# A change to a kernel

A Trainium2 kernel in raw Bass. Each change is traced through the code before it is run; then its result is given, and at the end why.

## The inputs

From the reference program:

~~~python
D_MODEL = 1024
BATCH = 1
SEQ = 1024
DEPTH = 1
D_POOL = D_MODEL
POOL_WINDOWS = (2, 4, 8, 16)
POOL_GROUPS = len(POOL_WINDOWS)
POOL_GROUP_WIDTH = D_POOL // POOL_GROUPS
D_SSM = D_MODEL
SSM_GROUP = 16
SSM_GROUPS = D_SSM // SSM_GROUP
SSM_STATE = 64
DT_MIN = 1e-3
DT_MAX = 1e-1
RMS_EPS = 1e-6
IN_SPLITS = (D_POOL, 2 * D_POOL, 2 * D_POOL + D_SSM, 2 * D_POOL + 2 * D_SSM,
             2 * D_POOL + 2 * D_SSM + D_MODEL)
IN_COLS = 2 * D_POOL + 2 * D_SSM + 2 * D_MODEL
kernel_name = 'hybrid_pool_s5_gated_block'
_drawn_inputs = setup_inputs
def setup_inputs(seed: int = 0) -> dict:
    key = jax.random.key(seed)
    ks = jax.random.split(key, 24)
    f32 = jnp.float32
    def nrm(k, shape, s):
        return jax.random.normal(k, shape, f32) * s
    G, P, H = SSM_GROUPS, SSM_STATE, SSM_GROUP
    n_idx = jnp.arange(P, dtype=f32)
    return {
        'x': nrm(ks[0], (BATCH, SEQ, D_MODEL), 1.0),
        'c': nrm(ks[1], (BATCH, D_MODEL), 1.0),
        'w_ada': nrm(ks[2], (DEPTH, D_MODEL, 3 * D_MODEL), 0.5 * D_MODEL ** -0.5),
        'b_ada': nrm(ks[3], (DEPTH, 3 * D_MODEL), 0.02),
        'norm_pre': 1.0 + nrm(ks[4], (DEPTH, D_MODEL), 0.02),
        'norm_post': 1.0 + nrm(ks[5], (DEPTH, D_MODEL), 0.02),
        'w_in': nrm(ks[6], (DEPTH, D_MODEL, IN_COLS), D_MODEL ** -0.5),
        'pool_w': nrm(ks[7], (DEPTH, POOL_GROUPS, POOL_GROUP_WIDTH, POOL_GROUP_WIDTH),
                      POOL_GROUP_WIDTH ** -0.5),
        'pool_scale': 1.0 + nrm(ks[8], (DEPTH, D_POOL), 0.02),
        'ssm_a_re': -0.5 + nrm(ks[9], (DEPTH, G, P), 0.01),
        'ssm_a_im': math.pi * n_idx + nrm(ks[10], (DEPTH, G, P), 0.01),
        'ssm_log_dt': jax.random.uniform(ks[11], (DEPTH, G), f32,
                                         math.log(DT_MIN), math.log(DT_MAX)),
        'ssm_b_re': nrm(ks[12], (DEPTH, G, P, H), (2 * H) ** -0.5),
        'ssm_b_im': nrm(ks[13], (DEPTH, G, P, H), (2 * H) ** -0.5),
        'ssm_c_re': nrm(ks[14], (DEPTH, G, H, P), P ** -0.5),
        'ssm_c_im': nrm(ks[15], (DEPTH, G, H, P), P ** -0.5),
        'ssm_d': nrm(ks[16], (DEPTH, G, H), 0.5),
        'glu_w': nrm(ks[17], (DEPTH, D_SSM, D_SSM), D_SSM ** -0.5),
        'glu_b': nrm(ks[18], (DEPTH, D_SSM), 0.02),
        'w_branch_pool': nrm(ks[19], (DEPTH, D_POOL, D_MODEL), D_POOL ** -0.5),
        'w_branch_ssm': nrm(ks[20], (DEPTH, D_SSM, D_MODEL), D_SSM ** -0.5),
        'w_out': nrm(ks[21], (DEPTH, D_MODEL, D_MODEL), D_MODEL ** -0.5),
    }
def setup_inputs(seed=0):
    import zlib
    import numpy as np
    out = dict(_drawn_inputs(seed))
    spreads = {}
    factors = {'norm_pre': 6.655,
     'norm_post': 22.46,
     'pool_scale': 25.821,
     'ssm_a_re': 64.0,
     'ssm_a_im': 43.256,
     'ssm_log_dt': 50.68,
     'ssm_b_re': 61.04,
     'ssm_b_im': 61.2,
     'ssm_c_re': 59.496,
     'ssm_c_im': 61.12,
     'glu_w': 6.216,
     'glu_b': 64.0}
    for name, (base, spread) in spreads.items():
        noise = np.random.default_rng([zlib.crc32(name.encode()), seed]).standard_normal(out[name].shape)
        drawn = base * np.exp(spread * noise) if base else spread * noise
        out[name] = __import__('jax').numpy.asarray(drawn.astype(out[name].dtype))
    for name, factor in factors.items():
        out[name] = (out[name] * factor).astype(out[name].dtype)
    return out
~~~

## The kernel

This version passes the check below. Parts that the changes do not touch are left out, as marked.

~~~python
from contextlib import ExitStack
import concourse.bass as bass
from concourse import mybir
from concourse.alu_op_type import AluOpType as ALU
ACT = mybir.ActivationFunctionType
F32 = mybir.dt.float32
F32R = mybir.dt.float32r
I32 = mybir.dt.int32
P = 128
D = 1024
KT = D // P
SEQ = 1024
CH = 8
NC = SEQ // CH
HALF = 512
G = 64
SG = 16
NS = 64
GB = P // SG
# ... lines 20 to 27 left out
for a in range(0, KT, 2):
    HOST += [("up", a), ("zp", a), ("us", a + 1), ("up", a + 1), ("zp", a + 1), ("us", a + 2) if a < 6 else ("gs", 4)]
HOST += [("gs", 5)]
for a in range(0, KT, 2):
    HOST += [("gp", a), ("bp", a), ("gp", a + 1), ("ga", a), ("ga", a + 1), ("bp", a + 1)]
for a in range(KT):
    HOST += [("zs", a), ("gl", a)]
HOST += [("gs", 6), ("gs", 7)] + [("bs", n) for n in range(KT)]
FIRST = [("gs", n) for n in range(KT)] + [("zs", 0)]
PAIRS = [("us", a) for a in range(0, KT, 2)] + [("gp", a) for a in range(0, KT, 2)] + [("zs", a) for a in (1, 3, 5)]
NP = len(PAIRS)
USES, JOBS = list(FIRST), list(FIRST)
for m in range(KT):
    USES += [("up", m), ("zp", m)]
    JOBS += [("up", m)] + ([("pp", m - 2), ("pp", m - 1)] if m in (2, 4, 6) else []) + [("zp", m)]
# ... lines 43 to 56 stand in the diff
S_ORDER = [(j, i) for j in range(NP) for i in (P1, P2, P6, P5, P7, P4, P3)]
S_POS = {u: n for n, u in enumerate(S_ORDER)}
RING, BANKS = 8, 5
ADDS = {P6: 1, P2: 2, P7: 3, P4: 5, P5: 6, P3: 7}
# ... lines 61 to 69 left out
def previous(p):
    if p == 4:
        return JOB[USES[0]]
# ... lines 73 to 87 left out
        self.eng, self.sem, self.k = eng, sem, 0
# ... lines 89 to 96 left out
def build(nc, x, c_d, cols_d, consts_d, a_re_d, a_im_d, log_dt_d, bc_d, w_ada_d, wstream_d, pool_d, w_out_d, out):
    ctx = ExitStack()
    with ctx:
        def sem(name):
            return ctx.enter_context(nc.semaphore(name))
        def psum(name):
            return ctx.enter_context(nc.psum_tensor(name, [P, 2 * HALF], F32))
        cur = [-(-nc.sbuf_base // 64) * 64]
        def at(name, shape, offset, dt=F32):
            return nc.alloc_sbuf_tensor_at(name, shape, dt, offset=offset)
# ... lines 107 to 128 left out
        gt = [new(f"gt{s}", [P, SEQ]) for s in range(2)]
# ... lines 130 to 135 left out
        cur[0] = a_at + 24 * TILE
        def hb(q, k):
            return bop[:, 2 * (k // 4):2 * (k // 4) + 2, q, k % 4, :]
        def halves(ap):
            return ap.rearrange("p (f m) -> p f m", f=2)
# ... lines 141 to 155 left out
        y_raw = at("y_raw", big, b_at)
# ... lines 157 to 198 left out
        y_act = ssm("y_act", [P, GB, NC])
# ... lines 200 to 220 left out
        r8 = new("r8", [P, KT, GB])
        stat = new("stat", [P, 6, 8])
        ones = at("ones", [P, P], cur[0])
# ... lines 224 to 229 stand in the diff
        npre, b_ada = cols[:, 0:8], cols[:, 8:32]
        npost, pscale, glu_b = cols[:, 32:40], cols[:, 40:48], cols[:, 48:56]
        ident = consts[:, 0:128]
# ... lines 233 to 242 stand in the diff
        coef_d = scratch("coef_d", [KT, P, GB * CF])
        b12_d = scratch("b12_d", [4, P, HALF])
        win_d = scratch("win_d", [KT, P, SEQ])
        wout_d = scratch("wout_d", [KT, P, SEQ])
        cos_d = scratch("cos_d", [KT // 2, P, SEQ])
        sin_d = scratch("sin_d", [KT // 2, P, SEQ])
        k_d = scratch("k_d", [KT, SG, GB, CH, SG])
        u_d = scratch("u_d", [KT, P, SEQ])
        y_d = scratch("y_d", [KT, P, SEQ])
        yp_d = scratch("yp_d", [KT, P, SEQ])
        m1_d = scratch("m1_d", [KT, P, SEQ])
        gs_d = scratch("gs_d", [KT, P, SEQ])
        gp_d = scratch("gp_d", [KT, P, SEQ])
        zs_d = scratch("zs_d", [KT, P, SEQ])
        pair_d = {"us": u_d, "gp": gp_d, "zs": zs_d}
        def two(name):
            return [sem(name + "0"), sem(name + "1")]
        small_in = sem("small_in")
        ada_in = [sem(f"ada_in{q}") for q in range(KT)]
# ... lines 262 to 268 stand in the diff
        x_sums, x_var, x_root, x_scaled = sem("x_sums"), sem("x_var"), sem("x_root"), sem("x_scaled")
        h_ready, h_done = sem("h_ready"), sem("h_done")
        b12_stored, b12_in, b12_hi, b12_lo = (sem("b12_stored"), sem("b12_in"), sem("b12_hi"),
# ... lines 272 to 277 left out
        pair_in = two("pair_in")
        pair_sum, pair_hi, pair_lo = sem("pair_sum"), sem("pair_hi"), sem("pair_lo")
        st_done, copied, added, func_done = sem("st_done"), sem("copied"), sem("added"), sem("func_done")
        pair_stored = two("pair_stored")
# ... lines 282 to 287 left out
        win_in, wout_in, taps_in, tables_in, u_loaded = (sem("win_in"), sem("wout_in"), sem("taps_in"),
                                                         two("tables_in"), two("u_loaded"))
# ... lines 290 to 292 left out
        y_done, y_taken, y_stored = sem("y_done"), sem("y_taken"), sem("y_stored")
        pw_in, pw_hi_done, pw_ready = sem("pw_in"), sem("pw_hi_done"), sem("pw_ready")
        pooled, pool_hi_done, pool_lo_done = sem("pooled"), sem("pool_hi_done"), sem("pool_lo_done")
        yp_stored = two("yp_stored")
        gs_stored = two("gs_stored")
        zs_stored = sem("zs_stored")
        y_loaded = sem("y_loaded")
        m1_stored = two("m1_stored")
        in_hi_done, in_lo_done = sem("in_hi_done"), sem("in_lo_done")
# ... lines 302 to 308 stand in the diff
        o_sums, o_var, o_root, o_ready = sem("o_sums"), sem("o_var"), sem("o_root"), sem("o_ready")
        out_stored = two("out_stored")
        block = ctx.enter_context(nc.Block())
# ... lines 312 to 320 stand in the diff
            tt, stt, ts = nc.vector.tensor_tensor, nc.vector.scalar_tensor_tensor, nc.vector.tensor_scalar
            var, root, r, t = stat[:, 1, cols_], stat[:, 2, cols_], stat[:, 3, cols_], stat[:, 4, cols_]
            steps.do(nc.vector.reciprocal(r, root))
            steps.do(tt(t, r, r, ALU.mult))
            steps.do(stt(t, t, -0.5, var, ALU.mult, ALU.mult))
            steps.do(stt(t, t, 1.5, r, ALU.add, ALU.mult))
# ... lines 327 to 378 left out
        def exp(steps, out_, in_, width):
            do = steps.do
            tt, stt, ts = nc.vector.tensor_tensor, nc.vector.scalar_tensor_tensor, nc.vector.tensor_scalar
# ... lines 382 to 406 left out
        def reduced_angles(steps):
            do, stt = steps.do, nc.vector.scalar_tensor_tensor
# ... lines 409 to 417 left out
        def sine(steps):
            do = steps.do
            tt, stt, ts = nc.vector.tensor_tensor, nc.vector.scalar_tensor_tensor, nc.vector.tensor_scalar
# ... lines 421 to 427 left out
        def cos_sin(steps):
            do = steps.do
            tt, stt, ts = nc.vector.tensor_tensor, nc.vector.scalar_tensor_tensor, nc.vector.tensor_scalar
# ... lines 431 to 516 left out
        def _(sp):
            def load_w(p):
                if p >= 2:
                    sp.wait_ge(raw_free[p % 2], p // 2)
                sp.dma_start(raw[p % 2][:, :, :], wstream_d[HOST.index(USES[p])]).then_inc(raw_in[p % 2], 16)
# ... lines 522 to 524 left out
            def load_pair(j):
# ... lines 526 to 532 left out
                kind, a = PAIRS[j]
# ... lines 534 to 569 left out
            def load_cfp(e):
                for q in range(2):
                    half_p = slice(NS * q, NS * q + NS)
                    sp.dma_start((cfp if e == 0 else cfp_a)[half_p, :, :], coef_d[2 * e + q][half_p, :].rearrange("p (g f) -> p g f", f=CF)[:, :, IO:CF]).then_inc(cfp_in, 16)
            def made(chunk):
                kind, b = chunk
# ... lines 576 to 586 left out
                else:
# ... lines 588 to 590 left out
                    for j in range(CH):
                        sp.dma_start(k_d[b][:, :, j, :], ks[SG * j:SG * j + SG, :, :]).then_inc(k_stored, 16)
                    if b + 1 < KT:
                        load_cf(b + 1)
            def store_pair(j):
                kind, a = PAIRS[j]
# ... lines 597 to 600 left out
                sp.dma_start(pair_d[kind][a], gt[j % 2][:, :]).then_inc(pair_stored[j % 2], 16)
                sp.dma_start(pair_d[kind][a + 1], rt[j % 2][:, :]).then_inc(pair_stored[j % 2], 16)
# ... lines 603 to 609 left out
            sp.wait_ge(job_out[slot(("zs", 0))], evicted(("zs", 0)))
            sp.dma_start(zs_d[0], gt[0][:, :]).then_inc(zs_stored, 16)
            for j in range(NP):
# ... lines 613 to 618 left out
                if j == NP - 1:
# ... lines 620 to 627 left out
                    for p in (len(FIRST), len(FIRST) + 1):
                        sp.dma_start(raw[p % 2][:, :, :], wstream_d[HOST.index(USES[p])]).then_inc(raw_in[p % 2], 16)
# ... lines 630 to 635 left out
            def load_u(b):
                src = u_d[b].rearrange("(g h) (t c) -> t h g c", h=SG, t=CH)
                for t in range(CH):
                    sp.dma_start(u_in[b % 2][SG * t:SG * t + SG, :, :], src[t]).then_inc(u_loaded[b % 2], 16)
            def load_wout(b):
                sp.dma_start(wout[:, :, :, :].rearrange("p g t h -> p (g t h)"), wout_d[b]).then_inc(wout_in, 16)
            def load_taps(b):
                for t in range(CH):
                    sp.dma_start(taps[SG * t:SG * t + SG, :, 0:CH - t, :], k_d[b][:, :, t:CH, :]).then_inc(taps_in, 16)
            def load_tables(b):
                src = slice(NS * (b % 2), NS * (b % 2) + NS)
                for dst, table in ((cos_t[b % 2], cos_d[b // 2]), (sin_t[b % 2], sin_d[b // 2])):
                    for r in range(2):
# ... lines 649 to 659 stand in the diff
            load_wout(0)
            pair_read(NP - 1)
            for s in range(2):
# ... lines 663 to 679 stand in the diff
                if not last:
                    load_win(m + 1)
                if m:
# ... lines 683 to 685 left out
                    if not last:
                        load_u(m + 1)
# ... lines 688 to 697 stand in the diff
                if m + 2 < KT:
                    sp.wait_ge(cos_stored, 16 * (m // 2 + 2))
# ... lines 700 to 705 stand in the diff
                sp.dma_start(yp_in[n], yp_d[n]).then_inc(tile_in[n], 16)
            for n in range(FROM_TILE):
                if n == 3:
                    sp.wait_ge(y_done, KT - 1)
                    sp.wait_ge(sq_ready, KT - 1)
                load_yp(n)
# ... lines 712 to 723 stand in the diff
            sp.wait_ge(job_out[slot(("pp", 7))], evicted(("pp", 7)))
            load_gp(0)
            load_w(p + 3)
            sp.wait_ge(y_stored, 16 * CH * KT)
            sp.wait_ge(in_lo_done, KT)
            sp.wait_ge(zs_stored, 32)
# ... lines 730 to 743 stand in the diff
                if n + 1 < KT:
                    load_gp(n + 1)
# ... lines 746 to 752 stand in the diff
                sp.wait_ge(gated, KT - 1 + n)
                sp.dma_start(gt[n][:, :], gs_d[n]).then_inc(g_in[n], 16)
            for n in range(KT):
                sp.wait_ge(in_lo_done, 2 * KT + n + 1)
                sp.dma_start(wo_raw[:, n, :], w_out_d[n * P:n * P + P, :]).then_inc(tile_in[n], 16)
            for n in range(KT):
                if n + 3 < KT:
                    load_w(USE["bs", n + 3])
                sp.wait_ge(m_lo_done, n + 1)
                if n + 2 < KT:
                    sp.dma_start(rt[n % 2][:, :], m1_d[n + 2]).then_inc(reload_in[n % 2], 16)
                    sp.dma_start(gt[n % 2][:, :], gs_d[n + 2]).then_inc(g_in[n % 2], 16)
# ... lines 765 to 779 left out
        def _(act):
            fn = nc.scalar.activation
            def split_hi(p):
                act.wait_ge(raw_in[p % 2], 16 * (p // 2) + 16)
                if previous(p) is not None:
                    act.wait_ge(mm_done, previous(p) + 1)
                fn((wx_hi if p == 2 else w_hi[p % 2])[:, :, :], raw[p % 2][:, :, :], ACT.Copy).then_inc(hi_done, 1)
            act.wait_ge(c_in, 16)
            fn(silu_row[:, :], silu_row[:, :], ACT.Silu).then_inc(silu_ready, 1)
            act.wait_ge(small_in, 16 * 5)
            fn(glub[:, :], glu_b, ACT.Copy, scale=0.5)
            for half_ in range(2):
                for t in range(4 * half_, 4 * half_ + 4):
# ... lines 793 to 795 left out
                    fn(gt[t % 2][:, :], x_tok[:, t, :], ACT.Square, accum_out=stat[:, 0, t:t + 1]).then_inc(x_sums, 1)
                act.wait_ge(x_var, half_ + 1)
                cols4 = slice(4 * half_, 4 * half_ + 4)
                fn(stat[:, 2, cols4], stat[:, 1, cols4], ACT.Sqrt).then_inc(x_root, 1)
            split_hi(0)
            split_hi(1)
            for k in range(KT):
# ... lines 803 to 807 left out
                fn(hb(0, k), halves(h_full[k][:, :]), ACT.Copy).then_inc(h_hi_done, 1)
            split_hi(2)
            act.wait_ge(h_done, KT)
            def evac(u, dst, func, **kw):
                act.wait_ge(mm_done, JOB[u] + 1)
# ... lines 813 to 815 left out
                fn(dst, src, func, **kw).then_inc(job_out[slot(u)], 1)
            def t_high(k):
                act.wait_ge(b12_stored, 16 * 4)
                act.wait_ge(t_made, 4 * k + 4)
                fn(t_hi[:, k, :, :], t_f[:, k, :, :], ACT.Copy).then_inc(t_hi_done, 1)
# ... lines 821 to 835 left out
            def pair_high(j, i):
# ... lines 837 to 842 left out
                if o >= RING:
                    act.wait_ge(st_done, S_POS[divmod(o - RING, 7)] + 1)
                elif o >= 4:
                    act.wait_ge(mm_done, JOB[FIRST[-1 if o < 6 else -2]] + 1)
# ... lines 847 to 850 left out
                fn(r_hi[o % RING // 4][:, o % 4, :].rearrange("p (k m) -> p k m", m=P), src, ACT.Copy).then_inc(pair_hi, 1)
            def copy_p1(j):
# ... lines 853 to 857 left out
                act.wait_ge(st_done, S_POS[j, P1] + 1)
                fn(gt[j % 2][:, 0:HALF], banks[S_POS[j, P1] % BANKS], ACT.Copy).then_inc(copied, 1)
            def prep_out(chunk):
# ... lines 861 to 866 left out
                fn(win_new[:, :, :].rearrange("p g q -> p (g q)"), psa[:, :], ACT.Copy).then_inc(win_ready, 1)
                act.wait_ge(a_done, b + 1)
                act.wait_ge(k_stored, 16 * CH * b)
                fn(ks[:, :, :].rearrange("p g h -> p (g h)"), psb[:, 0:P], ACT.Copy).then_inc(k_taken, 1)
# ... lines 871 to 879 left out
            for j in range(NP):
                kind, a = PAIRS[j]
# ... lines 882 to 894 left out
                else:
                    act.wait_ge(b12_in, 16 * 4)
                    fn(bop[:, 1, 0, :, :], b12[:, :, :], ACT.Copy).then_inc(b12_hi, 1)
                    act.wait_ge(st_done, S_POS[j, P7] + 1)
# ... lines 899 to 901 left out
                if kind != "us":
                    func, scale = (ACT.Tanh, 0.5) if kind == "gp" else (ACT.Silu, 1.0)
                    act.wait_ge(added, 7 * j + 6)
                    fn(rt[j % 2][:, :], rt[j % 2][:, :], func, scale=scale).then_inc(func_done, 1)
                    act.wait_ge(added, 7 * j + 7)
                    fn(gt[j % 2][:, :], gt[j % 2][:, :], func, scale=scale).then_inc(func_done, 1)
            def swap_x(m):
# ... lines 909 to 911 left out
                fn(sw2[0:NS, :], psa[NS:P, :], ACT.Copy)
                fn(sw2[NS:P, :], psa[0:NS, :], ACT.Copy, scale=-1.0).then_inc(swapped, 1)
            def swap_z(m):
                act.wait_ge(z_ready, m + 1)
                fn(sw[0:NS, :, :], st[NS:P, :, :], ACT.Copy)
                fn(sw[NS:P, :, :], st[0:NS, :, :], ACT.Copy, scale=-1.0).then_inc(swapped, 1)
            def y_out(m):
# ... lines 919 to 924 stand in the diff
                if i and m % 2 == 0:
                    act.wait_ge(mm_done, JOB["pp", m - 1] + 1)
                fn(pool_hi[:, m % 2, :].rearrange("p (t c) -> p t c", c=NC), by_residue(pb if i % 2 == 0 else pa),
                   ACT.Copy).then_inc(pool_hi_done, 1)
            act.wait_ge(st_done, len(S_ORDER))
# ... lines 930 to 932 left out
            for m in range(KT):
                i, p = m // 2, USE["up", m]
                if m:
                    act.wait_ge(pooled, m)
# ... lines 937 to 951 stand in the diff
                split_hi(p + 3)
            act.wait_ge(pooled, KT)
            evac(("zs", 7), pu[:, PAD:], ACT.Silu)
            def in_high(n):
# ... lines 956 to 958 left out
                else:
                    act.wait_ge(job_out[slot(("pp", n))], evicted(("pp", n)))
                    src = rt[n % 2][:, :]
                fn(hb(0, n), halves(src), ACT.Copy).then_inc(in_hi_done, 1)
            for n in range(FROM_TILE):
                in_high(n)
            split_hi(USE["bp", 1])
# ... lines 966 to 973 stand in the diff
            act.wait_ge(y_loaded, 16 * KT)
            for n in range(KT):
# ... lines 976 to 993 stand in the diff
            def wo_high(n):
                act.wait_ge(tile_in[n], 16 * 3 if n < FROM_TILE else 16 * 2)
                fn(wo_hi[n], wo_raw[:, n, :], ACT.Copy).then_inc(in_hi_done, 1)
            for n in range(KT - 1):
# ... lines 998 to 1003 stand in the diff
            act.wait_ge(mm_done, JOB["bs", 7] + 1)
            wo_high(3)
# ... lines 1006 to 1009 left out
            for t in range(CH):
                if t:
                    act.wait_ge(o_sums, t)
                if t < CH - 1:
                    act.wait_ge(mm_done, JOB["out", t] + 1)
                    fn(squares[:, :], ps[slot(("out", t))][:, :], ACT.Square, accum_out=stat[:, 0, t:t + 1]).then_inc(o_sums, 1)
                else:
                    for f in range(2):
                        act.wait_ge(mm_done, JOB["out", t] + 1 + f)
# ... lines 1019 to 1021 left out
                fn(stat[:, 2, t:t + 1], stat[:, 1, t:t + 1], ACT.Sqrt).then_inc(o_root, 1)
        @block.vector
        def _(dve):
            tt, stt = nc.vector.tensor_tensor, nc.vector.scalar_tensor_tensor
# ... lines 1026 to 1028 left out
            def split_lo(p):
                dve.wait_ge(hi_done, SPLIT[USES[p]] + 1)
                hi, lo = (wx_hi, wx_lo) if p == 2 else (w_hi[p % 2], w_lo[p % 2])
                tt(lo[:, :, :], raw[p % 2][:, :, :], hi[:, :, :].bitcast(F32), ALU.subtract).then_inc(raw_free[p % 2], 1)
# ... lines 1033 to 1037 left out
            for half_ in range(2):
                cols4 = slice(4 * half_, 4 * half_ + 4)
                dve.wait_ge(x_sums, 4 * half_ + 4)
                ts(stat[:, 1, cols4], stat[:, 0, cols4], 1.0 / D, EPS, ALU.mult, ALU.add).then_inc(x_var, 1)
# ... lines 1042 to 1049 left out
            dve.wait_ge(silu_ready, 1)
            do(ts(g_col[:, :], b_ada[:, KT:2 * KT], 1.0, None, ALU.add))
            def scale_shift(k):
                dve.wait_ge(ada_in[k], 32)
                rows = ada[:, 2 * (k // 4):2 * (k // 4) + 2, :, k % 4, :]
                row_sum(halves(mod_out[:, 0, :]), rows[:, :, 1, :], mod_acc[:, KT + k:KT + k + 1]).then_inc(mod_acc_done, 1)
                row_sum(halves(mod_out[:, 1, :]), rows[:, :, 0, :], mod_acc[:, k:k + 1]).then_inc(mod_acc_done, 1)
# ... lines 1057 to 1060 left out
            def split_h(k):
                dve.wait_ge(h_hi_done, k + 1)
                tt(hb(1, k), halves(h_full[k][:, :]), hb(0, k).bitcast(F32), ALU.subtract).then_inc(h_done, 1)
# ... lines 1064 to 1285 left out
            def rotate_out(m):
# ... lines 1287 to 1292 left out
                tt(sq[:, :, 1:NC], st[:, :, 0:NC - 1], sw[:, :, 0:NC - 1], ALU.subtract).then_inc(sq_ready, 1)
            def pooled_in(m):
                return pb if m // 2 % 2 == 0 else pa
            def pooling(m):
                i = m // 2
                dve.wait_ge(job_out[slot(("up", m))], evicted(("up", m)))
# ... lines 1299 to 1308 left out
                tt(first(o), pfix[:, :, :], first(pu), ALU.subtract).then_inc(pooled, 1)
            def pool_low(m):
                dve.wait_ge(pool_hi_done, m + 1)
                tt(pool_lo[:, m % 2, :].rearrange("p (t c) -> p t c", c=NC), by_residue(pooled_in(m)),
                   pool_hi[:, m % 2, :].bitcast(F32).rearrange("p (t c) -> p t c", c=NC),
                   ALU.subtract).then_inc(pool_lo_done, 1)
            def yp_out(n):
                dve.wait_ge(mm_done, JOB["pp", n] + 1)
                if n >= 2:
                    dve.wait_ge(yp_stored[n % 2], 16 * (n // 2))
                stt(rt[n % 2][:, :], ps[slot(("pp", n))][:, :], pscale[:, n:n + 1], gt[n % 2][:, :],
                    ALU.mult, ALU.mult).then_inc(job_out[slot(("pp", n))], 1)
            def pool_weights_low(i):
                dve.wait_ge(pw_hi_done, i + 1)
                tt(pw_lo[:, :, :], pw_raw[:, :, :], pw_hi[:, :, :].bitcast(F32), ALU.subtract).then_inc(pw_ready, 1)
# ... lines 1324 to 1342 left out
            def in_low(n):
                dve.wait_ge(in_hi_done, n + 1)
                src = yp_in[n] if n < FROM_TILE else rt[n % 2][:, :]
                tt(hb(1, n), halves(src), hb(0, n).bitcast(F32), ALU.subtract).then_inc(in_lo_done, 1)
# ... lines 1347 to 1351 left out
            def m1_out(n):
                dve.wait_ge(gp_in, 16 * n + 16)
                dve.wait_ge(mm_done, JOB["bp", n] + 1)
                if n >= 2:
                    dve.wait_ge(m1_stored[n % 2], 16 * (n // 2))
                stt(rt[n % 2][:, :], gt[0][:, :], 1.0, ps[slot(("bp", n))][:, :], ALU.add, ALU.mult).then_inc(job_out[slot(("bp", n))], 1)
            def gate_sum(n):
                p = USE["ga", n]
                dve.wait_ge(raw_in[p % 2], 16 * (p // 2) + 16)
                if n:
                    dve.wait_ge(gate_taken, n)
                stt(psa[:, :], raw[p % 2][:, :, :].rearrange("p k m -> p (k m)"), 1.0, silu_row[:, :], ALU.mult, ALU.mult,
                    accum_out=mod_acc[:, n % 2:n % 2 + 1]).then_inc(raw_free[p % 2], 1)
                dve.wait_ge(raw_free[p % 2], p // 2 + 1)
                stt(gate_col[:, n:n + 1], mod_acc[:, n % 2:n % 2 + 1], b_ada[:, n + 16:n + 17],
                    npost[:, n:n + 1], ALU.add, ALU.mult).then_inc(gate_taken, 1)
            def y_low(n):
# ... lines 1369 to 1404 stand in the diff
            def merge(n):
                q, last = n % 2, n == KT - 1
                if last:
# ... lines 1408 to 1410 left out
                dve.wait_ge(mm_done, JOB["bs", n] + 1)
                stt(gt[q][:, :], gt[q][:, :], 1.0, ps[slot(("bs", n))][:, :], ALU.add, ALU.mult).then_inc(job_out[slot(("bs", n))], 1)
                dve.wait_ge(job_out[slot(("bs", n))], evicted(("bs", n)))
                dve.wait_ge(reload_in[q], 16 * (n // 2) + 16)
                tt(rt[q][:, :], gt[q][:, :], rt[q][:, :], ALU.add).then_inc(m_sum, 1)
                if last:
# ... lines 1417 to 1419 left out
                tt(m_lo[:, n, :], rt[q][:, :], m_hi[:, n, :].bitcast(F32), ALU.subtract).then_inc(m_lo_done, 1)
# ... lines 1421 to 1426 left out
            dve.wait_ge(row_ready, 1)
            for t in range(CH):
                one = slice(t, t + 1)
                last = t == CH - 1
                bank = ps[slot(("out", t))]
                dve.wait_ge(o_sums, t + 1 + last)
                if last:
                    do(tt(stat[:, 0, one], stat[:, 0, one], stat[:, 5, one], ALU.add))
                ts(stat[:, 1, one], stat[:, 0, one], 0.25 / D, EPS, ALU.mult, ALU.add).then_inc(o_var, 1)
# ... lines 1436 to 1440 left out
                for n, part in enumerate(parts):
                    stt(gt[t % 2][:, part], bank[:, part], stat[:, 4, one], gate_row[:, part],
                        ALU.mult, ALU.mult).then_inc(job_out[slot(("out", t))], 1)
                    dve.wait_ge(job_out[slot(("out", t))], evicted(("out", t)) + n)
                    dve.wait_ge(reload_in[t % 2], 16 * (5 + t // 2))
                    tt(gt[t % 2][:, part], gt[t % 2][:, part], rt[t % 2][:, part], ALU.add).then_inc(o_ready, 1)
        @block.tensor
        def _(pe):
            mm = nc.tensor.matmul
            h = tuple(lambda k, f, q=q: bop[:, 2 * (k // 4) + f, q, k % 4, :] for q in range(2))
            def plain(hi, lo):
                return tuple(lambda k, f, x=x: x[:, k, f * HALF:f * HALF + HALF] for x in (hi, lo))
            def k_step(u, k, x_hi, x_lo):
                p = USE[u]
                hi, lo = (wx_hi, wx_lo) if p == 2 else (w_hi[p % 2], w_lo[p % 2])
                for q, (a, b) in enumerate(((hi, x_hi), (hi, x_lo), (lo, x_hi))):
                    for f in range(2):
                        last = mm(ps[slot(u)][:, f * HALF:f * HALF + HALF], a[:, k, :], b(k, f),
                                  start=k == 0 and q == 0, stop=k == KT - 1 and q == 2)
# ... lines 1460 to 1467 stand in the diff
                    if split is not None:
                        pe.wait_ge(in_lo_done, split + k + 1)
                    last = k_step(u, k, *xs)
                last.then_inc(mm_done, 1)
            def x_transposed(k):
                if k >= 2:
                    pe.wait_ge(h_ready, k - 1)
                for t in range(CH):
                    last = mm(xt[k % 2][:, t * P:t * P + P], x_tok[:, t, k * P:k * P + P], diag[:, t, :],
                              start=True, stop=True)
                last.then_inc(xt_done, 1)
# ... lines 1479 to 1483 left out
            for k in range(KT):
# ... lines 1485 to 1487 left out
                for n in range(2):
                    last = k_step(("gs", n), k, *h)
                    if k == KT - 1:
                        last.then_inc(mm_done, 1)
            for u in FIRST[2:]:
                product(u, h)
            def part_a(chunk):
# ... lines 1495 to 1499 left out
                for g in range(GB):
                    vg = v[:, g, :, :].rearrange("p j h -> p (j h)")
                    last = nc.tensor.transpose(psa[:, g * P:g * P + P], vg, ident)
                last.then_inc(turned, 1)
                pe.wait_ge(k_taken, b)
                for g in range(GB):
                    vg = v[:, g, :, :].rearrange("p j h -> p (j h)")
                    last = mm(psb[:, g * SG:g * SG + SG], vg, cc[:, g, :], start=True, stop=True)
                last.then_inc(a_done, 1)
# ... lines 1509 to 1513 left out
            def half_product(j, i):
                o = 7 * j + i
                pe.wait_ge(pair_lo, o + 1)
# ... lines 1517 to 1526 stand in the diff
                    if wide_b is None:
                        n = {P5: 0, P6: 1, P7: 2, P4: 3}[i]
                        b_hi, b_lo = t_hi[:, k, n, :], t_lo[:, k, n, :]
                    else:
                        b_hi, b_lo = (bop[:, wide_b, q, k, :] for q in range(2))
                    w = slice(k * P, k * P + P)
                    a_hi, a_lo = r_hi[o % RING // 4][:, o % 4, w], r_lo[o % RING // 4][:, o % 4, w]
                    for q, (a, b) in enumerate(((a_hi, b_hi), (a_hi, b_lo), (a_lo, b_hi))):
                        last = mm(bank, a, b, start=k == 0 and q == 0, stop=k == 3 and q == 2)
                last.then_inc(st_done, 1)
# ... lines 1537 to 1548 stand in the diff
                pe.wait_ge(win_in, 16 * m + 16)
                pe.wait_ge(u_loaded[m % 2], 16 * CH * (m // 2) + 16 * CH)
                pe.wait_ge(x_taken, m)
                for g in range(GB):
                    last = mm(psa[:, g * P:g * P + P], win[:, g, :], u_in[m % 2][:, g, :], start=True, stop=True)
                last.then_inc(x_done, 1)
            def part_c(m):
# ... lines 1556 to 1558 left out
                pe.wait_ge(y_taken, m)
                if m == 0:
                    pe.wait_ge(added, 7 * NP)
                for g in range(GB):
                    mm(psb[:, g * P:g * P + P], taps[:, g, :, :].rearrange("p r h -> p (r h)"), u_in[m % 2][:, g, :],
                       start=True, stop=False)
                    last = mm(psb[:, g * P:g * P + P], wout[:, g, :, :].rearrange("p r h -> p (r h)"), sq[:, g, :],
                              start=False, stop=True)
                last.then_inc(y_done, 1)
# ... lines 1568 to 1574 stand in the diff
                            last = mm(ps[slot(u)][:, f * HALF:f * HALF + HALF], a[:, 2 * q + k, :],
                                      b[:, k, f * HALF:f * HALF + HALF],
                                      start=k == 0 and p == 0, stop=k == 1 and p == 2)
                last.then_inc(mm_done, 1)
            def pool_pair_ready(i):
                pe.wait_ge(pw_ready, i + 1)
                pe.wait_ge(pool_lo_done, 2 * i + 2)
# ... lines 1582 to 1588 stand in the diff
                product(("up", m), h)
                if even and m:
# ... lines 1591 to 1594 left out
                    pool_product(m - 1)
                if m:
# ... lines 1597 to 1603 stand in the diff
            pool_pair_ready(3)
            pool_product(6)
            part_c(7)
            pool_product(7)
            for n in range(KT):
                product(("bp", n), h, 0 if n == 0 else None)
# ... lines 1610 to 1630 stand in the diff
                            pe.wait_ge(m_lo_done, k + 1)
                            pe.wait_ge(in_lo_done, 3 * KT + k + 1)
# ... lines 1633 to 1704 left out
~~~

## The check

Each version is built for the chip and then run in the instruction-level simulator with its race detector on. The run must end, and the outputs must be finite and agree with the reference within bounds. A version can fail by a data race, a semaphore race, a deadlock, NaN or inf, wrong values, a read of memory that it has not written, or a refusal by the build. The simulator fills memory that was never written with NaN and refuses most reads of bytes that still belong to an earlier tile. The race detector takes semaphore waits and drains, with what follows from them, as order. Queue order serves between TensorE's matmuls and transposes, except in the row-tile case below; on another engine it does not order a compute instruction's write after an earlier compute instruction's read, whatever the distance. It also counts as data races, when nothing orders them, two engines on one PSUM bank and 32-partition quadrant, reads included; two matmuls from different row tiles of one tiling mode into one bank and quadrant; and two Pool instructions in which different Q7 cores both read or both write the same 16 partitions, the cores being counted from each operand's start partition. A wait on an engine's compute instruction covers its earlier compute instructions. Most reads of SBUF or PSUM bytes last written under another tensor's name are refused, padding included.

## Change 1, to the kernel above

~~~diff
--- before.py
+++ after.py
@@ -43,14 +43,16 @@
 USES += [("zs", 7)]
 JOBS += [("zs", 7), ("pp", 6), ("pp", 7)]
 for a in range(0, KT, 2):
-    USES += [("bp", a), ("bp", a + 1), ("ga", a), ("ga", a + 1)]
     JOBS += [("bp", a), ("bp", a + 1)]
-for kind in ("gl", "bs"):
-    USES += [(kind, n) for n in range(KT)]
-    JOBS += [(kind, n) for n in range(KT)]
+USES += [("bp", n) for n in range(KT)]
+for a in range(0, KT, 2):
+    USES += [("gl", a), ("gl", a + 1), ("ga", a), ("ga", a + 1)]
+USES += [("bs", n) for n in range(KT)]
+JOBS += [("gl", n) for n in range(KT)] + [("bs", n) for n in range(KT)]
 JOBS += [("out", t) for t in range(KT)]
 USE = {u: p for p, u in enumerate(USES)}
 JOB = {u: j for j, u in enumerate(JOBS)}
+SLOT = [j if j < 3 else (j - 1) % 2 for j in range(len(JOBS))]
 SPLIT = {u: s for s, u in enumerate([u for u in USES if u[0] != "ga"])}
 FROM_TILE = 6
 P1, P2, P6, P5, P3, P4, P7 = range(7)
@@ -224,6 +226,7 @@
         pw_raw = new("pw_raw", [P, 4, P])
         gate_row = at("gate_row", [P, D], cur[0])
         silu_row = at("silu_row", [P, D], cur[0])
+        zs_t = [gt[1], at("zs_t", [P, SEQ], cur[0])]
         pw_hi = new("pw_hi", [P, 4, P], F32R)
         pw_lo = new("pw_lo", [P, 4, P], F32R)
         assert cur[0] <= nc.sbuf_usable_end, cur[0]
@@ -233,10 +236,10 @@
         sign = consts[:, 128:129]
         inv_n = consts[:, 149:213].rearrange("p (g t c) -> p g t c", t=CH, c=2)
         dmask = consts[:, 213:229]
-        ps = [psum("ps0"), psum("ps1")]
         psa = psum("psa")
+        ps = [psum("ps0"), psum("ps1"), psa]
         psb = psum("psb")
-        banks = [ps[1][:, 0:HALF], ps[1][:, HALF:D], ps[0][:, 0:HALF], ps[0][:, HALF:D], psb[:, HALF:D]]
+        banks = [psb[:, HALF:D], ps[1][:, 0:HALF], ps[0][:, 0:HALF], ps[0][:, HALF:D], ps[1][:, HALF:D]]
         xt = [psa, psb]
         def scratch(name, shape):
             return nc.dram_tensor(name, shape, F32).ap()
@@ -262,7 +265,7 @@
         tile_in = [sem(f"tile_in{n}") for n in range(KT)]
         raw_in, raw_free = two("raw_in"), two("raw_free")
         hi_done, mm_done = sem("hi_done"), sem("mm_done")
-        job_out = two("job_out")
+        job_out = two("job_out") + [sem("job_out2")]
         c_in, silu_ready, mod_ready = sem("c_in"), sem("silu_ready"), sem("mod_ready")
         mod_acc_done = sem("mod_acc_done")
         xt_done, h_hi_done = sem("xt_done"), sem("h_hi_done")
@@ -302,7 +305,7 @@
         gate_taken, diag_ready, row_done, row_ready = (sem("gate_taken"), sem("diag_ready"),
                                                        sem("row_done"), sem("row_ready"))
         reload_in = two("reload_in")
-        gp_in, zs_in = sem("gp_in"), sem("zs_in")
+        gp_in, zs_in = sem("gp_in"), two("zs_in")
         gated, yz_done = sem("gated"), sem("yz_done")
         g_in = two("g_in")
         m_sum, m_hi_done, m_lo_done = sem("m_sum"), sem("m_hi_done"), sem("m_lo_done")
@@ -312,9 +315,9 @@
         def by_residue(z):
             return z[:, PAD:].rearrange("p (c t) -> p t c", t=CH)
         def slot(u):
-            return JOB[u] % 2
+            return SLOT[JOB[u]]
         def evicted(u):
-            return JOB[u] // 2 + 1
+            return SLOT[:JOB[u] + 1].count(slot(u))
         x_view = x.rearrange("o (c t) d -> (o t) c d", t=CH)
         o_view = out.rearrange("o (c t) d -> (o t) c d", t=CH)
         def newton(steps, cols_, factor):
@@ -649,11 +652,6 @@
                         sp.dma_start(dst[NS * r:NS * r + NS, :, :].rearrange("p g c -> p (g c)"), table[src]).then_inc(tables_in[b % 2], 16)
             def load_pw(i):
                 sp.dma_start(pw_raw[:, :, :], pool_d[i]).then_inc(pw_in, 16)
-            def store_y(b):
-                sp.wait_ge(y_taken, b + 1)
-                dst = y_d[b].rearrange("(g h) (t c) -> t h g c", h=SG, t=CH)
-                for r in range(CH):
-                    sp.dma_start(dst[CH - 1 - r], y_act[SG * r:SG * r + SG, :, :]).then_inc(y_stored, 16)
             def store_yp(n):
                 sp.wait_ge(job_out[slot(("pp", n))], evicted(("pp", n)))
                 sp.dma_start(yp_d[n], rt[n % 2][:, :]).then_inc(yp_stored[n % 2], 16)
@@ -663,17 +661,17 @@
                 sp.wait_ge(pair_stored[s], 32 * 2)
             load_win(0)
             load_u(0)
+            load_w(USE["up", 1])
+            load_w(USE["zp", 1])
+            sp.wait_ge(st_done, len(S_ORDER))
+            load_tables(0)
             store_pair(NP - 1)
+            load_cfp(1)
+            load_pw(0)
             sp.wait_ge(taps_zero, 1)
             load_taps(0)
-            sp.wait_ge(st_done, len(S_ORDER))
-            load_tables(0)
-            load_cfp(1)
-            load_pw(0)
             load_u(1)
             load_tables(1)
-            load_w(USE["up", 1])
-            load_w(USE["zp", 1])
             for m in range(KT):
                 i, p, last = m // 2, USE["up", m], m == KT - 1
                 sp.wait_ge(x_done, m + 1)
@@ -688,10 +686,6 @@
                 if m >= 2 and m % 2 == 0:
                     store_yp(m - 2)
                     store_yp(m - 1)
-                    sp.wait_ge(pw_ready, i)
-                    load_pw(i)
-                if m:
-                    store_y(m - 1)
                 load_w(p + 4)
                 for chunk in TABLE_AT.get(m, ()):
                     made(chunk)
@@ -700,6 +694,9 @@
                     sp.wait_ge(sin_stored, 16 * (m // 2 + 2))
                     sp.wait_ge(sq_ready, m + 1)
                     load_tables(m + 2)
+                if m % 2 and not last:
+                    sp.wait_ge(pw_ready, i + 1)
+                    load_pw(i + 1)
                 load_w(p + 5)
             def load_yp(n):
                 sp.wait_ge(yp_stored[n % 2], 16 * (n // 2) + 16)
@@ -712,12 +709,10 @@
             sp.wait_ge(job_out[slot(("zs", 7))], evicted(("zs", 7)))
             sp.dma_start(zs_d[7], pu[:, PAD:]).then_inc(zs_stored, 16)
             sp.wait_ge(mm_done, JOB["pp", 7] + 1)
-            sp.dma_start(silu_row[:, :], c_d).then_inc(c_in, 16)
-            store_y(KT - 1)
             def load_gp(n):
                 sp.dma_start(gt[0][:, :], gp_d[n]).then_inc(gp_in, 16)
             def load_zs(n):
-                sp.dma_start(gt[1][:, :], zs_d[n]).then_inc(zs_in, 16)
+                sp.dma_start(zs_t[n % 2][:, :], zs_d[n]).then_inc(zs_in[n % 2], 16)
             p = USE["bp", 0]
             for s in range(2):
                 sp.wait_ge(pair_stored[s], 32 * ((NP + 1 - s) // 2))
@@ -730,14 +725,13 @@
             for n in range(KT):
                 sp.dma_start(y_raw[:, n, :], y_d[n]).then_inc(y_loaded, 16)
             load_zs(0)
+            load_zs(1)
             for n in range(KT):
-                if n:
-                    load_w(p + 2 * n + 3)
-                load_w(p + 2 * n + 4)
+                load_w(p + n + 4)
                 if n >= 4:
-                    for k in (2 * n - 7, 2 * n - 6):
+                    for k in (2 * n - 6, 2 * n - 5):
                         if k < KT:
-                            sp.wait_ge(yz_done, k)
+                            sp.wait_ge(yz_done, k - 1)
                             load_zs(k)
                 sp.wait_ge(job_out[slot(("bp", n))], evicted(("bp", n)))
                 sp.dma_start(m1_d[n], rt[n % 2][:, :]).then_inc(m1_stored[n % 2], 16)
@@ -746,7 +740,9 @@
             for n in range(2):
                 sp.wait_ge(m1_stored[n], 16 * 4)
                 sp.dma_start(rt[n][:, :], m1_d[n]).then_inc(reload_in[n], 16)
-            for p in range(USE["gl", 3], USE["bs", 3]):
+            sp.wait_ge(yz_done, KT)
+            sp.dma_start(silu_row[:, :], c_d).then_inc(c_in, 16)
+            for p in range(USE["bp", 0] + KT + 4, USE["bs", 3]):
                 load_w(p)
             for n in range(2):
                 sp.wait_ge(gs_stored[n], 16 * 4)
@@ -919,6 +915,11 @@
                 act.wait_ge(y_done, m + 1)
                 act.wait_ge(y_stored, 16 * CH * m)
                 fn(y_act[:, :, :].rearrange("p g c -> p (g c)"), psb[:, :], ACT.Gelu_apprx_tanh).then_inc(y_taken, 1)
+            def store_y(m):
+                act.wait_ge(y_taken, m + 1)
+                dst = y_d[m].rearrange("(g h) (t c) -> t h g c", h=SG, t=CH)
+                for r in range(CH):
+                    act.dma_start(dst[CH - 1 - r], y_act[SG * r:SG * r + SG, :, :]).then_inc(y_stored, 16)
             def pool_high(m):
                 i = m // 2
                 act.wait_ge(pooled, m + 1)
@@ -937,15 +938,17 @@
                 evac(("up", m), by_residue(pu), ACT.Copy)
                 split_hi(p + 2)
                 swap_x(m)
+                if m:
+                    y_out(m - 1)
+                pool_high(m)
+                swap_z(m)
                 if m % 2 == 0:
                     act.wait_ge(pw_in, 16 * i + 16)
                     if i:
                         act.wait_ge(mm_done, JOB["pp", m - 1] + 1)
                     fn(pw_hi[:, :, :], pw_raw[:, :, :], ACT.Copy).then_inc(pw_hi_done, 1)
                 if m:
-                    y_out(m - 1)
-                pool_high(m)
-                swap_z(m)
+                    store_y(m - 1)
                 if m >= 2:
                     act.wait_ge(job_out[slot(("pp", m - 2))], evicted(("pp", m - 2)))
                 evac(("zp", m), gt[m % 2][:, :], ACT.Silu)
@@ -966,8 +969,7 @@
             y_out(KT - 1)
             for n in range(FROM_TILE, KT):
                 in_high(n)
-            act.wait_ge(c_in, 32)
-            fn(silu_row[:, :], silu_row[:, :], ACT.Silu).then_inc(silu_ready, 1)
+            store_y(KT - 1)
             following = [("bp", n) for n in range(2, KT)] + [("gl", 0), ("gl", 1)]
             split_hi(USE[following[0]])
             split_hi(USE[following[1]])
@@ -976,18 +978,17 @@
                 fn(y_hi[:, n, :], y_raw[:, n, :], ACT.Copy).then_inc(in_hi_done, 1)
             for u in following[2:]:
                 split_hi(USE[u])
+            act.wait_ge(c_in, 32)
+            fn(silu_row[:, :], silu_row[:, :], ACT.Silu).then_inc(silu_ready, 1)
             for n in range(KT):
                 act.wait_ge(yz_done, KT)
                 act.wait_ge(job_out[slot(("bp", 7))], evicted(("bp", 7)))
                 if n >= 2:
                     act.wait_ge(gated, n - 1)
                 evac(("gl", n), gt[n % 2][:, :], ACT.Tanh, scale=0.5, bias=glub[:, n:n + 1])
-                split_hi(USE["gl", n] + 2)
+                split_hi(USE[("gl", n + 2) if n + 2 < KT else ("bs", n + 2 - KT)])
                 act.wait_ge(gated, n + 1)
                 fn(hb(0, n), halves(y_raw[:, n, :]), ACT.Copy).then_inc(in_hi_done, 1)
-                if n == 4:
-                    act.wait_ge(row_done, 1)
-                    fn(gate_row[:, :], psa[:, :], ACT.Copy).then_inc(row_ready, 1)
             def m_high(n):
                 act.wait_ge(m_sum, n + 1)
                 fn(m_hi[:, n, :], rt[n % 2][:, :], ACT.Copy).then_inc(m_hi_done, 1)
@@ -998,6 +999,9 @@
                 if n < KT - 2:
                     split_hi(USE["bs", n] + 2)
                 m_high(n)
+                if n == 4:
+                    act.wait_ge(row_done, 1)
+                    fn(gate_row[:, :], psa[:, :], ACT.Copy).then_inc(row_ready, 1)
             act.wait_ge(raw_free[1], len(USES) // 2)
             for n in range(3):
                 wo_high(n)
@@ -1369,36 +1373,34 @@
                 dve.wait_ge(in_hi_done, KT + n + 1)
                 tt(y_lo[:, n, :], y_raw[:, n, :], y_hi[:, n, :].bitcast(F32), ALU.subtract).then_inc(in_lo_done, 1)
             def yz(n):
-                dve.wait_ge(zs_in, 16 * n + 16)
+                dve.wait_ge(zs_in[n % 2], 16 * (n // 2) + 16)
                 dve.wait_ge(in_lo_done, KT + n + 1)
-                stt(y_raw[:, n, :], gt[1][:, :], 0.5, y_raw[:, n, :], ALU.mult, ALU.mult).then_inc(yz_done, 1)
-            split_lo(USE["bp", 1])
-            dve.wait_ge(silu_ready, 2)
+                stt(y_raw[:, n, :], zs_t[n % 2][:, :], 0.5, y_raw[:, n, :], ALU.mult, ALU.mult).then_inc(yz_done, 1)
             for n in range(KT):
-                if n >= 4:
-                    yz(2 * n - 8)
-                if n:
-                    split_lo(USE[("bp", n + 1) if n + 1 < KT else ("gl", 0)])
-                gate_sum(n)
+                split_lo(USE[("bp", n + 1) if n + 1 < KT else ("gl", 0)])
                 if n == 3:
                     for k in range(KT):
                         y_low(k)
                 if n >= 4:
+                    yz(2 * n - 8)
                     yz(2 * n - 7)
                 m1_out(n)
             split_lo(USE["gl", 1])
+            dve.wait_ge(yz_done, KT)
+            for n in range(KT):
+                if n == 0:
+                    dve.wait_ge(silu_ready, 2)
+                gate_sum(n)
+                dve.wait_ge(job_out[slot(("gl", n))], evicted(("gl", n)))
+                stt(y_raw[:, n, :], gt[n % 2][:, :], 1.0, y_raw[:, n, :], ALU.add, ALU.mult).then_inc(gated, 1)
+                split_lo(USE[("gl", n + 2) if n + 2 < KT else ("bs", n + 2 - KT)])
+                dve.wait_ge(in_hi_done, 2 * KT + n + 1)
+                dve.wait_ge(gated, n + 1)
+                tt(hb(1, n), halves(y_raw[:, n, :]), hb(0, n).bitcast(F32), ALU.subtract).then_inc(in_lo_done, 1)
             dve.wait_ge(gate_taken, KT)
             nc.vector.memset(ones[:, :], 1.0).then_inc(diag_ready, 1)
             for k in range(KT):
                 ts(gate_row[:, k * P:k * P + P], ident, gate_col[:, k:k + 1], None, ALU.mult).then_inc(diag_ready, 1)
-            dve.wait_ge(yz_done, KT)
-            for n in range(KT):
-                dve.wait_ge(job_out[slot(("gl", n))], evicted(("gl", n)))
-                stt(y_raw[:, n, :], gt[n % 2][:, :], 1.0, y_raw[:, n, :], ALU.add, ALU.mult).then_inc(gated, 1)
-                split_lo(USE["gl", n] + 2)
-                dve.wait_ge(in_hi_done, 2 * KT + n + 1)
-                dve.wait_ge(gated, n + 1)
-                tt(hb(1, n), halves(y_raw[:, n, :]), hb(0, n).bitcast(F32), ALU.subtract).then_inc(in_lo_done, 1)
             def wo_low(n):
                 dve.wait_ge(in_hi_done, 3 * KT + n + 1)
                 tt(wo_lo[:, n, :], wo_raw[:, n, :], wo_hi[n].bitcast(F32), ALU.subtract).then_inc(in_lo_done, 1)
@@ -1460,8 +1462,8 @@
                 return last
             def begin(u):
                 pe.wait_ge(raw_free[USE[u] % 2], USE[u] // 2 + 1)
-                if JOB[u] >= 2:
-                    pe.wait_ge(job_out[slot(u)], JOB[u] // 2)
+                if evicted(u) > 1:
+                    pe.wait_ge(job_out[slot(u)], evicted(u) - 1)
             def product(u, xs, split=None):
                 begin(u)
                 for k in range(KT):
@@ -1517,10 +1519,9 @@
                 n = S_POS[j, i]
                 if n >= BANKS:
                     free(*S_ORDER[n - BANKS])
-                elif n == 0:
-                    pe.wait_ge(job_out[1], len(FIRST) // 2)
-                elif n == 2:
-                    pe.wait_ge(job_out[0], (len(FIRST) + 1) // 2)
+                elif n in (1, 2):
+                    s = 2 - n
+                    pe.wait_ge(job_out[s], SLOT[:len(FIRST)].count(s))
                 bank = banks[n % BANKS]
                 wide_b = {P1: 0, P2: 2, P3: 3}.get(i)
                 for k in range(4):
@@ -1537,12 +1538,12 @@
             pe.wait_ge(t_done, 4)
             for j in range(NP):
                 half_product(j, P1)
+                half_product(j, P2)
                 part_a(CHUNK_AT.get((j - 1, "b")))
-                half_product(j, P2)
                 half_product(j, P6)
                 half_product(j, P5)
+                half_product(j, P7)
                 part_a(CHUNK_AT.get((j, "a")))
-                half_product(j, P7)
                 half_product(j, P4)
                 half_product(j, P3)
             def part_b(m):
@@ -1568,7 +1569,7 @@
             def pool_product(n):
                 u = ("pp", n)
                 q = n % 2
-                pe.wait_ge(job_out[slot(u)], JOB[u] // 2)
+                pe.wait_ge(job_out[slot(u)], evicted(u) - 1)
                 for k in range(2):
                     for p, (a, b) in enumerate(((pw_hi, pool_hi), (pw_hi, pool_lo), (pw_lo, pool_hi))):
                         for f in range(2):
@@ -1582,7 +1583,7 @@
             pe.wait_ge(b12_lo, 1)
             pe.wait_ge(k_taken, KT)
             for n in range(7 * NP - BANKS, 7 * NP):
-                if n % BANKS in (0, 1):
+                if n % BANKS in (2, 3):
                     free(*S_ORDER[n])
             for m in range(KT):
                 even = m % 2 == 0
@@ -1597,7 +1598,7 @@
                     part_c(m - 1)
                 if m == 0:
                     for n in range(7 * NP - BANKS, 7 * NP):
-                        if n % BANKS in (2, 3):
+                        if n % BANKS in (1, 4):
                             free(*S_ORDER[n])
                 product(("zp", m), h)
             product(("zs", 7), h)
@@ -1610,21 +1611,21 @@
             y = plain(y_hi, y_lo)
             for n in range(KT):
                 product(("gl", n), y, KT if n == 0 else None)
+            for n in range(KT):
+                product(("bs", n), h, 2 * KT if n == 0 else None)
                 if n == 3:
                     pe.wait_ge(diag_ready, KT + 1)
                     for f in range(2):
                         last = mm(psa[:, f * HALF:f * HALF + HALF], ones[:, :], gate_row[:, f * HALF:f * HALF + HALF],
                                   start=True, stop=True)
                     last.then_inc(row_done, 1)
-            for n in range(KT):
-                product(("bs", n), h, 2 * KT if n == 0 else None)
             def out_tile(t, k, f, first, final):
                 for q, (a, b) in enumerate(((m_hi, wo_hi[k]), (m_hi, wo_lo[:, k, :]), (m_lo, wo_hi[k]))):
                     ins = mm(ps[slot(("out", t))][:, f * HALF:f * HALF + HALF], a[:, k, t * P:t * P + P],
                              b[:, f * HALF:f * HALF + HALF], start=first and q == 0, stop=final and q == 2)
                 return ins
             for t in range(CH):
-                pe.wait_ge(job_out[slot(("out", t))], JOB["out", t] // 2)
+                pe.wait_ge(job_out[slot(("out", t))], evicted(("out", t)) - 1)
                 if t < CH - 1:
                     for k in range(KT):
                         if t == 0:
~~~

### Trace

1. Hunks in diff order.
- USES and JOBS: bp 0..7 are contiguous, then gl,gl,ga,ga groups, then bs. SLOT is new.
- zs_t[1] is new at cur[0].
- ps gains psa; banks are permuted. job_out and zs_in are extended.
- slot and evicted read SLOT.
- store_y moves from sp to act.
- sp's prologue, the pw loads, the c reload, load_w and load_zs are reordered.
- act: pw_hi comes after swap_z, Silu comes later, and the gate_row copy moves to the bs loop.
- dve: gate_sum moves to the gl loop, and the diagonal follows it.
- pe: half_product/part_a order, free residues, and the row product during bs.

2. Slots. FIRST is jobs 0..8, so SLOT is 0,1,2,0,1,0,1,0,1. gs2 takes psa; gs3 has evicted = 2 and waits for job_out[0] ≥ 1 (gs0). gs5 waits for gs3. From job 3 each job waits for the job two before it. up2=13 slot 0, pp0=14 slot 1, pp1=15 slot 0, zp2=16 slot 1, up3=17 slot 0. Can ACT and DVE increments on one job_out swap? pp1 (DVE) precedes up3 (ACT) on slot 0, and `begin` for up3 waits for `evicted(u) - 1`, which includes pp1. The same wait orders every pair. The last out tile increments twice, but nothing later uses its slot.

3. Does gs2 overwrite psa while xt[0] is still read? gs0 reaches k=7 before gs2, and it consumes halves that ACT and DVE derive from h_full[7], behind the reads of xt. psa's next writer is part_a. It now follows half_product(0,P2), n=1, which waits for job_out[1] ≥ 4. That is zs0's eviction on ACT, job 8, and it covers ACT's earlier gs2 eviction. The exact gs evictions are in lines left out, but evac is an ACT function.

4. Banks. n=0 is psb upper, n=1 ps1 lower, n=2 and 3 ps0, n=4 ps1 upper. Waits n=1 → job_out[1] ≥ 4 and n=2 → job_out[0] ≥ 4 cover both pairs. psb upper held only xt[1] in the printed lines. part_a writes psb[:,0:128], a different 2 KiB bank. At the end, n runs 72..76; up0 is job 9, slot 0, banks 2,3, and `in (2, 3)` frees them; zp0 is slot 1, banks 1,4, and `in (1, 4)` does. part_c(0) waits for added 77 for psb.

5. Half-product order now equals S_ORDER around part_a. Can moving part_a behind P7 form a cycle? P7 needs pair_lo 7j+7. Whether ACT reaches prep_out of the chunk before that pair_high is in lines 871-894, left out. The ring wait for o=7j+6 names pair j-1's P4, so the ring itself permits early preparation. Open.

6. Raw weights. bp0=26, gl0=34, gl1=35, ga0=36, ga1=37, gl2=38, gl6=46, ga6=48, ga7=49, bs0=50. DVE even order after the bp loop: 34, gate_sum 36, split 38, gate_sum 40, 42, ..., 48, 50. Odd: 35, 37, 39, ..., 49, 51. Counts agree: gate_sum(0) waits for raw_free[0] ≥ 19 after making it 19. sp loads 30..37 in the bp loop and then `range(USE["bp", 0] + KT + 4, USE["bs", 3])`, 38..52. None is skipped or doubled. act's `split_hi(USE[("gl", n + 2)...])` follows SPLIT's order.

7. Does sp block DVE in the bp loop? n=4: load_w(34) needs raw_free[0] ≥ 17, which is split_lo(bp6), the head of DVE's trip 5. DVE trip 4 needs zs 0 and 1, preloaded, and gp 4, loaded in sp trip 3. sp then loads zs 2 (yz_done ≥ 1) and 3 (≥ 2) before DVE's yz(2). n=6: load_w(36) needs gl0's split, head of trip 7; zs 6,7 follow at yz_done 5,6. n=7: load_w(37) needs gl1's split, after m1_out(7), whose gp 7 came in sp trip 6. All advance. load_w(38) waits for gate_sum(0), which needs c: sp waits for yz_done 8, loads c, and act reaches Silu after its bp and gl0/gl1 splits. DVE runs gate_sum(0) before waiting for gl0's eviction, so ACT's split_hi(38) can proceed.

8. zs_t[1] overlaps pw_hi/pw_lo, silu_row and gate_row. The load follows sp's `mm_done, JOB["pp", 7] + 1`, so pw readers are done. Each overwrite has its own name: DMA writes zs_t, yz reads zs_t; c goes to silu_row after yz_done 8; gate_row's diagonal follows `gate_taken, KT`, whose last increment comes after the silu_row reads. gt[1], the other slot, takes gl1 only after `yz_done, KT`. Reuse of either slot waits for yz_done k-1, right for a pair of buffers.

9. psa late: gate_sum writes it on DVE, all before diag_ready; PE's row product waits for `diag_ready, KT + 1`; ACT copies after row_done at bs n=4. PE reaches the row after bs3, while DVE makes the diagonal before merge, so no cycle. ones is written after the gl evictions, which follow pw_raw's reads.

10. store_y on act. `y_taken, m + 1` precedes eight DMAs of +16; y_out(m) waits for 128m, and store_y(m-1) was issued a trip before. ACT DMAs are HWDGE and legal by the Trainium skill's DMA page. For tile 7, sp waits for 1024 on y_stored; ACT gets there after in_high(6), in_high(7), which need pp6 and pp7 evictions, not sp's later loads.

11. pw_hi after swap_z. load_pw(i+1) waits for pw_ready i+1 and covers both readers of pw_raw. ACT's swap_z waits for z_ready; if DVE called pool_weights_low before making z, both would stall. DVE's loop is in lines 1324-1342, left out and unchanged. Open.

12. sp prologue. load_w(11) needs raw_free[1] ≥ 5 and load_w(12) needs raw_free[0] ≥ 6, the splits of up0 and zp0. Both now precede load_tables(0) and store_pair(10). ACT in trip 0 calls split_hi(p+2), so its splits of up0 and zp0 stand before the loop, in lines left out. If a wait for the last pair_stored stood before them, a hang would follow; the store protects gt[0] only until evac(("zp",0)), so splits need not wait. The order is unseen. Likewise tables(0) now comes behind st_done but no longer behind store_pair's waits or taps_zero; the printed lines show no overlap with pair buffers.

13. Weighing. No printed line yields a certain fault; slot, bank, raw and alias counts all agree. Deadlock from steps 5, 11 or 12 ranks first among the possible faults, then a race on the early tables. The riskiest new access is the zs_t[1] load over pw_hi/pw_lo, closed by sp's wait on mm_done for pp7. The forecast is a pass.

Verdict before the run: it passes the check (chance of passing: 70 in 100).

### Result

The version passed the check. It also gave the right result on a Trainium2 chip.

## Why change 1 passed

A near version deadlocked:

~~~text
DeadlockException: Deadlock detected!
simulate(): machine quiescent with 6 timeline(s) still parked — deadlock:
  Core 0: SP waits for DVE, DVE waits for ACT, ACT waits for SP.
  Core 0: SP is stuck at I-799 (DMACopy, kernel.py:524): raw_free1 (Sem120) is 14 and must be >= 15. DVE I-3562 (TensorTensor, kernel.py:1035) would add 1, but DVE is stuck at it; 14 more instructions would add to it.
  Core 0: DVE is stuck at I-3562 (TensorTensor, kernel.py:1035): hi_done (Sem121) is 29 and must be >= 30. ACT I-1878 (Activation, kernel.py:781) would add 1, but comes 1 instruction after I-1877, where ACT is stuck; 20 more instructions would add to it.
[cut]
~~~

From that version to this one:

~~~diff
--- before.py
+++ after.py
@@ -719,4 +719,5 @@
             sp.wait_ge(job_out[slot(("pp", 7))], evicted(("pp", 7)))
             load_gp(0)
+            load_w(p + 3)
             sp.wait_ge(y_stored, 16 * CH * KT)
             sp.wait_ge(in_lo_done, KT)
@@ -1388,4 +1389,7 @@
             dve.wait_ge(yz_done, KT)
             for n in range(KT):
+                if n == 0:
+                    dve.wait_ge(silu_ready, 2)
+                gate_sum(n)
                 dve.wait_ge(job_out[slot(("gl", n))], evicted(("gl", n)))
                 stt(y_raw[:, n, :], gt[n % 2][:, :], 1.0, y_raw[:, n, :], ALU.add, ALU.mult).then_inc(gated, 1)
@@ -1394,7 +1398,4 @@
                 dve.wait_ge(gated, n + 1)
                 tt(hb(1, n), halves(y_raw[:, n, :]), hb(0, n).bitcast(F32), ALU.subtract).then_inc(in_lo_done, 1)
-                if n == 0:
-                    dve.wait_ge(silu_ready, 2)
-                gate_sum(n)
             dve.wait_ge(gate_taken, KT)
             nc.vector.memset(ones[:, :], 1.0).then_inc(diag_ready, 1)
~~~

The easiest break is the two-slot weight ring on SP, DVE and ACT. With `bp0` at 26, `load_w(p + n + 4)` starts at 30. Use 29 (`bp`, 3) therefore depends on `load_w(p + 3)` before the loop; uses 27 and 28 come from `load_w(p + 4)` and `load_w(p + 5)` in the last m trip (p = 23).

The near version lacks that line, and its message fits. SP wants raw_free1 at 15, which is `load_w(31)`. DVE wants hi_done at 30, which is the split of use 29. ACT sits one instruction earlier, likely on `raw_in[1]` ≥ 240 for use 29, whose load was never issued.

The second hunk removes another cycle (not run). `load_w(38)` needs raw_free[0] ≥ 19, and the nineteenth increment is `gate_sum(0)`'s on use 36. The near version called `gate_sum(0)` after `split_lo` of `gl2`, use 38, which would wait for that very load. Now `gate_sum(n)` comes first, so releases follow USES within each slot: 36 before 38, 37 before 39.

The rule comes from the code's counting waits: every use needs a load, and releases must come in USES order on each slot.

The trace in hindsight. Step 6 decided it: it recounted the `gate_sum` and split order and the loads 30..37 and 38..52, and the orders and counts hold. Only its placing of 34 "after the bp loop" is false: `split_lo` of `gl0` is the head of DVE's trip 7 in that loop, as step 7 says, and the first split after the loop is use 35. Its start at 30 left use 29 unchecked, the very load the near version lacked; step 13 instead named `zs_t[1]` as the riskiest place.

Step 2 is false in "From job 3 each job waits for the job two before it". Job 3 waits for job 0 and job 4 for job 1, three before; the distance is two only from job 5.

Steps 5, 11 and 12 rested on left-out lines. The pass settles their deadlock doubts and the early-tables race for the simulator. Step 3 left the gs evictions partly unseen as well.

To carry over. When the order of uses in a two-slot weight ring changes, list every use with the line that loads it, the hand-over between prologue and loop included. Then check that each slot's releases are issued in the same order as its uses.
